# A change to a kernel

A Trainium2 kernel in Tile. Each change is traced through the code before it is run; then its result is given, and at the end why.

## The inputs

From the reference program:

~~~python
D_MODEL = 2048
BATCH = 1
SEQ = 512
DEPTH = 1
N_MIXERS = 2
N_HEADS = 16
HEAD_DIM = 128
N_KV_GROUPS = 4
HEADS_PER_GROUP = N_HEADS // N_KV_GROUPS
CMP_BLOCK = 32
CMP_STRIDE = 16
CMP_HIDDEN = 2 * HEAD_DIM
SEL_BLOCK = 64
SEL_TOPK = 16
WINDOW = 512
Q_BLOCK = 128
N_GATES = 3
KV_WIDTH = N_KV_GROUPS * HEAD_DIM
NSA_IN_COLS = N_HEADS * HEAD_DIM + 6 * KV_WIDTH + N_GATES * N_HEADS
REL_BUCKETS = 32
REL_MAX_DIST = 128
SSM_GROUP = 16
SSM_GROUPS = D_MODEL // SSM_GROUP
SSM_STATE = 64
D_FF = ((8 * D_MODEL + 2) // 3 + 255) // 256 * 256
N_NSA_LAYERS = (DEPTH + N_MIXERS - 1) // N_MIXERS
N_S5_LAYERS = DEPTH // N_MIXERS
RMS_EPS = 1e-6
NEG_INF = -1e30
FORCE_SCORE = 1e9
kernel_name = "nsa_s5_interleaved_hybrid"
_drawn_inputs = setup_inputs
def setup_inputs(seed: int = 0) -> dict:
    key = jax.random.key(seed)
    ks = jax.random.split(key, 32)
    def nrm(k, shape, scale):
        return jax.random.normal(k, shape, jnp.float32) * scale
    D, H, DH, G, N, C = D_MODEL, N_HEADS, HEAD_DIM, SSM_GROUPS, SSM_STATE, SSM_GROUP
    n_idx = jnp.arange(N, dtype=jnp.float32)
    return {
        "x": nrm(ks[0], (BATCH, SEQ, D), 1.0),
        "rel_bias": nrm(ks[1], (REL_BUCKETS, H), 0.2),
        "mix_norm_g": 1.0 + nrm(ks[2], (DEPTH, D), 0.02),
        "ffn_norm_g": 1.0 + nrm(ks[3], (DEPTH, D), 0.02),
        "final_norm_g": 1.0 + nrm(ks[4], (D,), 0.02),
        "nsa_w_in": nrm(ks[5], (N_NSA_LAYERS, D, NSA_IN_COLS), D ** -0.5),
        "nsa_w_out": nrm(ks[6], (N_NSA_LAYERS, H * DH, D), (H * DH) ** -0.5),
        "cmp_pos_k": nrm(ks[7], (N_NSA_LAYERS, CMP_BLOCK, DH), 0.1),
        "cmp_w1_k": nrm(ks[8], (N_NSA_LAYERS, CMP_BLOCK * DH, CMP_HIDDEN), (CMP_BLOCK * DH) ** -0.5),
        "cmp_w2_k": nrm(ks[9], (N_NSA_LAYERS, CMP_HIDDEN, DH), CMP_HIDDEN ** -0.5),
        "cmp_pos_v": nrm(ks[10], (N_NSA_LAYERS, CMP_BLOCK, DH), 0.1),
        "cmp_w1_v": nrm(ks[11], (N_NSA_LAYERS, CMP_BLOCK * DH, CMP_HIDDEN), (CMP_BLOCK * DH) ** -0.5),
        "cmp_w2_v": nrm(ks[12], (N_NSA_LAYERS, CMP_HIDDEN, DH), CMP_HIDDEN ** -0.5),
        "s5_A_re": -0.5 + nrm(ks[13], (N_S5_LAYERS, G, N), 0.01),
        "s5_A_im": math.pi * n_idx + nrm(ks[14], (N_S5_LAYERS, G, N), 0.01),
        "s5_log_dt": jax.random.uniform(ks[15], (N_S5_LAYERS, G), jnp.float32,
                                        math.log(1e-3), math.log(1e-1)),
        "s5_B_re": nrm(ks[16], (N_S5_LAYERS, G, N, C), (2 * C) ** -0.5),
        "s5_B_im": nrm(ks[17], (N_S5_LAYERS, G, N, C), (2 * C) ** -0.5),
        "s5_C_re": nrm(ks[18], (N_S5_LAYERS, G, C, N), (2 * N) ** -0.5),
        "s5_C_im": nrm(ks[19], (N_S5_LAYERS, G, C, N), (2 * N) ** -0.5),
        "s5_D": nrm(ks[20], (N_S5_LAYERS, D), 1.0),
        "s5_w_glu": nrm(ks[21], (N_S5_LAYERS, D, 2 * D), D ** -0.5),
        "ffn_w_in": nrm(ks[22], (DEPTH, D, 2 * D_FF), D ** -0.5),
        "ffn_w_out": nrm(ks[23], (DEPTH, D_FF, D), D_FF ** -0.5),
    }
def setup_inputs(seed=0):
    import zlib
    import numpy as np
    out = dict(_drawn_inputs(seed))
    spreads = {}
    factors = {'mix_norm_g': 8.0,
     'ffn_norm_g': 4.072,
     'final_norm_g': 8.207,
     'cmp_pos_k': 8.0,
     'cmp_pos_v': 8.0}
    for name, (base, spread) in spreads.items():
        noise = np.random.default_rng([zlib.crc32(name.encode()), seed]).standard_normal(out[name].shape)
        drawn = base * np.exp(spread * noise) if base else spread * noise
        out[name] = __import__('jax').numpy.asarray(drawn.astype(out[name].dtype))
    for name, factor in factors.items():
        out[name] = (out[name] * factor).astype(out[name].dtype)
    return out
~~~

## The kernel

This version passes the check below. Parts that the changes do not touch are left out, as marked.

~~~python
import math
from contextlib import ExitStack
import numpy as np
import concourse.bass as bass
import concourse.tile as tile
from concourse import mybir
from concourse._compat import with_exitstack
from concourse.masks import make_identity
F32 = mybir.dt.float32
F32R = mybir.dt.float32r
I32 = mybir.dt.int32
AF = mybir.ActivationFunctionType
OP = mybir.AluOpType
AX = mybir.AxisListType
PSUM = bass.MemoryType.PSUM
DRAM = bass.MemoryType.DRAM
S, D, H, DH, G, HPG = 512, 2048, 16, 128, 4, 4
NT, KC = S // 128, D // 128
WIN, DFF = 5168, 5632
NCMP, NB, MAXD = 31, 32, 128
EPS, NEG, SCALE = 1e-6, -1e30, DH ** -0.5
UL, CL = 640, 62
C_KC, C_VC, C_KS, C_VS, C_KW, C_VW, C_GL = (2048 + 512 * i for i in range(7))
RAW, CONV = 3, 4
N_SPILL = 4
NF = DFF // 128
N_PLAIN = 3
N_TAIL = 4
KEPT = (3, 8, 13, 17, 19)
SEVEN = [KEPT + x for x in ((5, 10, 15), (5, 10, 15, 0, 1, 2, 4)) + 2 * ((5, 10, 15, 0, 1, 2, 4, 6, 7),)]
ORDER = [tuple(range(22)),
         (3, 6, 5, 7, 0, 9, 8, 11, 10, 12, 1, 14, 13, 16, 2, 17, 15, 18, 4, 19, 20, 21),
         (5, 9, 3, 10, 11, 6, 12, 15, 8, 14, 0, 16, 13, 1, 18, 7, 17, 2, 19, 4, 20, 21),
         (5, 3, 10, 9, 15, 8, 0, 11, 1, 13, 2, 12, 4, 17, 6, 19, 7, 14, 16, 18, 20, 21)]
TP_GAP, HN_GAP = 40, 48
RESYNC = 14
SPREAD = 2560
def _bucket_onehot():
    def bucket(dist):
        n = np.maximum(dist, 0)
        f = np.float32
        big = (NB // 2 + (np.log(np.maximum(n, 1).astype(f) / f(NB // 2)) / f(math.log(MAXD / (NB // 2)))
                          * f(NB - NB // 2)).astype(np.int32))
        b = np.where(n < NB // 2, n, np.minimum(big, NB - 1))
        return np.where(dist >= 0, b, NB)
    b_idx, n_idx = np.meshgrid(np.arange(16), np.arange(CL), indexing="ij")
    dist = np.concatenate([511 - np.arange(UL), (465 + b_idx - 16 * n_idx).reshape(-1)])
    return (bucket(dist)[None, :] == np.arange(NB + 1)[:, None]).astype(np.float32)
def mat(t, row0, nk, col0, ncol, ld):
    return bass.AP(tensor=t.tensor, offset=t.offset + row0 * ld + col0,
                   ap=[[ld, 128], [128 * ld, nk], [1, ncol]])
class Weights:
    def __init__(self, nc, raw, conv, specs):
        self.nc, self.raw, self.conv, self.specs = nc, raw, conv, specs
        self.nd = self.ncv = self.nt = 0
        self.r, self.c, self.place, self.on_pool, self.low, self.sums = {}, {}, {}, set(), set(), {}
    def load(self):
        i = self.nd
        self.nd += 1
        nk, ncol, parts = self.specs[i]
        t = self.raw.tile([128, 1024], F32, name="raw")
        v = t[:, :nk * ncol].rearrange("p (k c) -> p k c", k=nk)
        for c0, c1, ap in parts:
            self.nc.sync.dma_start(v[:, :, c0:c1], ap)
        self.r[i] = v
    def split(self):
        i = self.ncv
        self.ncv += 1
        nk, ncol, _ = self.specs[i]
        if i in self.place:
            hi, lo = self.place.pop(i)
        else:
            c0 = 48 if i in self.low else 0
            hi = self.conv.tile([128, 1088], F32R, name="whi")[:, c0:]
            lo = self.conv.tile([128, 1088], F32R, name="wlo")[:, c0:]
        n = nk * ncol
        src = self.r.pop(i).rearrange("p k c -> p (k c)")
        rest = self.sums[i](src) if i in self.sums else None
        self.nc.scalar.activation(hi[:, :n], src, AF.Copy)
        eng = self.nc.gpsimd if i in self.on_pool else self.nc.vector
        eng.tensor_tensor(lo[:, :n], src, hi[:, :n].bitcast(F32), op=OP.subtract)
        self.c[i] = tuple(x[:, :n].rearrange("p (k c) -> p k c", k=nk) for x in (hi, lo))
        if rest:
            rest()
    def ahead(self, n):
        last = len(self.specs)
        while self.ncv < min(self.nt + n, last):
            if self.nd <= self.ncv:
                self.load()
            self.split()
        while self.nd < min(self.ncv + RAW, last):
            self.load()
    def take(self, ahead=2):
        self.ahead(ahead + 1)
        self.nt += 1
        return self.c.pop(self.nt - 1)
def granules(w_in, w1k, w1v, w_out, f_in, f_out):
    def cols(c0, n=256, k=4, kk=KC):
        return [(k, n, [(0, n, mat(w_in, 128 * k0, k, c0, n, WIN))]) for k0 in range(0, kk, k)]
    def two(ca, cb):
        return [(4, 256, [(0, 128, mat(w_in, 128 * k0, 4, ca, 128, WIN)),
                          (128, 256, mat(w_in, 128 * k0, 4, cb, 128, WIN))]) for k0 in range(0, KC, 4)]
    def mlp(w):
        return [(4, 256, [(0, 256, mat(w, 512 * i, 4, 0, 256, 256))]) for i in range(8)]
    def rows(w, ch, nk, c0, n):
        return (nk, n, [(0, n, mat(w, 128 * ch, nk, c0, n, D))])
    low = set()
    out = cols(C_KC) + cols(C_KC + 256) + cols(C_VC)
# ... lines 109 to 120 left out
    for g in range(G):
        out += cols(512 * g + 256)
        if g + 1 < G:
            c = 128 * (g + 1)
            out += two(C_KS + c, C_KW + c)
            low.update(range(len(out), len(out) + 4))
            out += two(C_VS + c, C_VW + c) + cols(512 * (g + 1))
    low.update(range(len(out), len(out) + 3 * N_SPILL))
    for cb in range(N_SPILL):
        out += [rows(w_out, 4 * i, 4, 256 * cb, 256) for i in range(3)]
    for cb in (2, 3):
        out += [rows(w_out, 2 * i, 2, 512 * cb, 512) for i in range(6)]
    marks = [len(out)]
    out += [rows(w_out, 12 + 2 * i, 2, 512 * cb, 512) for cb in range(4) for i in range(2)]
    for p in range(N_PLAIN):
        out += [(4, 256, [(0, 256, mat(f_in, 512 * i, 4, ffn_col(p), 256, 2 * DFF))]) for i in range(4)]
    return out, [rows(f_out, 2 * j, 2, 512 * b, 512) for b in range(4) for j in ORDER[b]], marks, low
def ffn_col(p):
    return 256 * (p // 2) + DFF * (p % 2)
@with_exitstack
def nsa_block(ctx: ExitStack, tc: tile.TileContext, x, rel_bias, mix_g, ffn_g, fin_g, w_in, w_out,
              pos_k, w1k, w2k, pos_v, w1v, w2v, f_in, f_out, onehot, out):
    nc = tc.nc
    mm, act, dve, pool = nc.tensor.matmul, nc.scalar.activation, nc.vector, nc.gpsimd
    ctx.enter_context(tc.manual_schedule())
    const = ctx.enter_context(tc.tile_pool(name="const", bufs=1))
    smallp = ctx.enter_context(tc.tile_pool(name="smallp", bufs=3))
    rawp = ctx.enter_context(tc.tile_pool(name="rawp", bufs=RAW))
    convp = ctx.enter_context(tc.tile_pool(name="convp", bufs=CONV))
    dram = ctx.enter_context(tc.tile_pool(name="dram", bufs=1, space=DRAM))
    front, early = ctx.enter_context(ExitStack()), ctx.enter_context(ExitStack())
    hnp = front.enter_context(tc.tile_pool(name="hnp", bufs=1))
    psx = early.enter_context(tc.tile_pool(name="psx", bufs=2, space=PSUM))
    specs, specs2, marks, low = granules(w_in, w1k, w1v, w_out, f_in, f_out)
    W = Weights(nc, rawp, convp, specs)
# ... lines 156 to 161 left out
    ident = const.tile([128, 128], F32, name="ident")
    make_identity(nc, ident)
    pool.memset(hnp.tile([128, HN_GAP], F32, name="hn_gap"), 0.0)
    hn_t = [hnp.tile([128, KC, S + 64], F32R, name=f"hn_{x}") for x in "hl"]
    hn_h, hn_l = (t[:, :, 16:16 + S] for t in hn_t)
    d_t = dram.tile([H, UL], F32, name="d_t")
    d_u = dram.tile([128, H * UL], F32, name="d_u")
    d_c = dram.tile([H, 16 * CL], F32, name="d_c")
    d_o = dram.tile([12, 2, 128, S], F32, name="d_o")
    d_h = dram.tile([S, 256 * N_SPILL], F32, name="d_h")
    d_r = dram.tile([NT, 128, D], F32, name="d_r")
    d_a = dram.tile([NF // 2, 128, 2 * S], F32, name="d_a")
    d_s = dram.tile([NF // 2, 2, 128, 1792], F32, name="d_s")
    def tok(t):
        return slice(128 * t, 128 * (t + 1))
    warm = const.tile([128, 1], F32, name="warm")
    epsc = const.tile([128, 1], F32, name="epsc")
    dve.memset(epsc, EPS)
    def rstd_steps(ss, y):
        a = smallp.tile([128, 1], F32, name="ms")
        b = smallp.tile([128, 1], F32, name="nt")
# ... lines 183 to 194 left out
    def rstd(ss):
        y = smallp.tile([128, 1], F32, name="rs")
        run(rstd_steps(ss, y))
        return y
    def scaled(src, y, gb, dst, n_pool):
        for j in range(4):
            c = slice(512 * j, 512 * (j + 1))
            if j < 4 - n_pool:
                dve.scalar_tensor_tensor(dst[:, c], src[:, c], y, gb[:, c], op0=OP.mult, op1=OP.mult)
            else:
                act(dst[:, c], src[:, c], AF.Copy, scale=y)
                pool.tensor_tensor(dst[:, c], dst[:, c], gb[:, c], op=OP.mult)
    def transposed(xn, js, tiles):
        ps = []
        for j, p in zip(js, tiles):
            p = p.rearrange("p (k c) -> p k c", k=4)
            for i in range(4):
                k = 4 * j + i
                nc.tensor.transpose(p[:, i], xn[:, 128 * k:128 * (k + 1)], ident)
            ps.append((slice(4 * j, 4 * j + 4), p))
        return ps
    def his(ps, t, to=None):
        for k, p in ps:
            act((to or (hn_h, hn_l))[0][:, k, tok(t)], p, AF.Copy)
    def los(ps, t, between=iter(()), to=None):
        h, l = to or (hn_h, hn_l)
        for k, p in ps:
            dve.tensor_tensor(l[:, k, tok(t)], p, h[:, k, tok(t)].bitcast(F32), op=OP.subtract)
            next(between, None)
            next(between, None)
    def turned(xn, js, t):
        ps = transposed(xn, js, [ps3.tile([128, 512], F32, name="pp") for _ in js])
        his(ps, t, n2_hl)
        los(ps, t, to=n2_hl)
    def three(o, ah, al, bh, bl, start, stop):
        mm(o, ah, bh, start=start, stop=False, skip_group_check=True)
        mm(o, ah, bl, start=False, stop=False, skip_group_check=True)
        mm(o, al, bh, start=False, stop=stop, skip_group_check=True)
    def ws(ps, gi, g, c0=0, c1=S, start=None, end=None, of=None):
        for u in range(2):
            cs = slice(128 * u, 128 * (u + 1))
            if end and gi == 3 and u:
                W.ahead(3)
            for k in range(4):
                kk = 4 * gi + k
                st = (kk == 0) if start is None else (start and kk == 0)
                three(ps[u][:, c0:c1], g[0][:, k, cs], g[1][:, k, cs],
                      *(x[:, kk, c0:c1] for x in of or (hn_h, hn_l)), st, kk == KC - 1)
                if end and gi == 3 and k == 3:
                    end(u)
                yield 650
    def run(gen):
        for _ in gen:
            pass
    def split_from(psum_ap, hi, lo, scale=None):
        if scale is None:
            act(hi, psum_ap, AF.Copy)
            dve.tensor_tensor(lo, psum_ap, hi.bitcast(F32), op=OP.subtract)
        else:
            act(hi, psum_ap, AF.Copy, scale=scale)
            dve.scalar_tensor_tensor(lo, psum_ap, scale, hi.bitcast(F32), op0=OP.mult, op1=OP.subtract)
    mixer = ctx.enter_context(ExitStack())
    keep = mixer.enter_context(tc.tile_pool(name="keep", bufs=1))
    qp = mixer.enter_context(tc.tile_pool(name="qp", bufs=3))
    gates = keep.tile([128, NT, H, 3], F32, name="gates")
    biasc = keep.tile([128, H, 55], F32, name="biasc")
    kcc_h = keep.tile([128, G, 32], F32R, name="kcc_h")
    kcc_l = keep.tile([128, G, 32], F32R, name="kcc_l")
    vcc = keep.tile([96, G, 128], F32R, name="vcc")
    KK, VV, Q = {}, {}, {}
    def kv_tiles(p, i):
        KK[i] = tuple(p.tile([128, 32 + 2 * S], F32R, name=f"k{i}{n}") for n in "hl")
        VV[i] = tuple(p.tile([128, NT, 256], F32R, name=f"v{i}{n}") for n in "hl")
    kv_tiles(keep, 0)
    def k_out(ps, i):
        kv = [k[:, 32:].rearrange("p (t b s) -> p b t s", b=2, s=128) for k in KK[i]]
        return lambda b: split_from(ps[b].rearrange("p (t s) -> p t s", s=128), kv[0][:, b], kv[1][:, b])
    def kc_out(g):
        for k, c in zip(KK[g % 2], (kcc_h, kcc_l)):
            act(k[:, :32], c[:, g].bitcast(F32), AF.Copy)
    def q_out(ps, h0):
        def end(u):
            Q[h0 + u] = tuple(qp.tile([128, S], F32R, name=f"q{n}") for n in "hl")
            split_from(ps[u], Q[h0 + u][0], Q[h0 + u][1], SCALE)
        return end
    with ExitStack() as st1:
        ps1 = st1.enter_context(tc.tile_pool(name="ps1", bufs=2, space=PSUM))
        turns = iter(range(1000))
        def proj_tiles(n=2):
            return [(ps1 if next(turns) % 4 > 1 else psx).tile([128, 512], F32, name="proj") for _ in range(n)]
        c0p = st1.enter_context(tc.tile_pool(name="c0p", bufs=1))
        posT = c0p.tile([128, 2, 32], F32, name="posT")
        pos = c0p.tile([32, 2, 128], F32, name="pos")
        tab = c0p.tile([H, UL + 16 * CL], F32, name="tab")
        with ExitStack() as st0:
            xp = st0.enter_context(tc.tile_pool(name="xp", bufs=1))
            xt = [xp.tile([128, D], F32, name=f"x{t}") for t in range(NT)]
            gb = xp.tile([128, D], F32, name="gb")
            junk = xp.tile([128, 1024], F32, name="junk")
            act(warm, epsc, AF.Sqrt)
            CUT = [(0, 1024, 1536, 2048)] + [(0, 1024, 2048)] * 3
            for t in range(NT):
                for c0, c1 in zip(CUT[t], CUT[t][1:]):
                    nc.sync.dma_start(xt[t][:, c0:c1], x[tok(t), c0:c1])
                if t:
                    W.load()
                else:
                    for i in range(2):
                        c = slice(1024 * i, 1024 * (i + 1))
                        nc.sync.dma_start(gb[:, c], mix_g[0:1, c].to_broadcast([128, 1024]))
            pool.dma_start(pos[:, 0], pos_k)
            pool.dma_start(pos[:, 1], pos_v)
            relt = xp.tile([NB + 1, H], F32, name="relt")
            oh = xp.tile([NB + 1, UL + 16 * CL], F32, name="oh")
            dve.memset(relt[NB:NB + 1, :], NEG)
            pool.dma_start(relt[:NB, :], rel_bias)
            pool.dma_start(oh, onehot)
            def squares(t, i):
                c0, c1 = CUT[t][i:i + 2]
                act(junk[:, :c1 - c0], xt[t][:, c0:c1], AF.Square, accum_out=ss[t][:, i:i + 1])
            ss = [xp.tile([128, len(CUT[t]) - 1], F32, name=f"ss{t}") for t in range(NT)]
            ys = [xp.tile([128, 1], F32, name=f"y{t}") for t in range(NT)]
            rs = [rstd_steps(ss[t], ys[t]) for t in range(NT)]
            def trs():
                return [ps1.tile([128, 512], F32, name=n) for n in ("tr", "mlp", "tr", "mlp")]
# ... lines 320 to 364 left out
            p = ps1.tile([128, 2, 32], F32, name="tr")
# ... lines 366 to 368 left out
            for c0, c1 in ((0, 512), (512, UL), (UL, UL + 496), (UL + 496, UL + 992)):
                p = ps1.tile([H, 512], F32, name="mlp" if c1 % 1024 == 512 or c1 == UL + 496 else "tr")
# ... lines 371 to 381 left out
        cp = st1.enter_context(tc.tile_pool(name="cp", bufs=1))
        blk_h = cp.tile([128, 32, G, 32], F32R, name="blk_h")
        blk_l = cp.tile([128, 32, G, 32], F32R, name="blk_l")
        kvT = cp.tile([128, G, S], F32, name="kvT")
        w2 = cp.tile([128, 2, 2, 128], F32, name="w2")
        hidT = cp.tile([128, 2, 128], F32, name="hidT")
# ... lines 388 to 391 left out
        def kv_out(ps, g0):
            return lambda u: act(kvT[:, g0 + u], ps[u], AF.Copy)
        def build_blk(i, g):
            f = cp.tile([128, 32, NCMP], F32, name="blkf", bufs=2)
            v = kvT[:, g].rearrange("p (c i) -> p i c", i=16)
            for a in range(2):
                dve.tensor_tensor(f[:, 16 * a:16 * a + 16], v[:, :, a:a + NCMP],
                                  posT[:, i, 16 * a:16 * a + 16].unsqueeze(2).to_broadcast([128, 16, NCMP]),
                                  op=OP.add)
            act(blk_h[:, :, g, :NCMP], f, AF.Copy)
            dve.tensor_tensor(blk_l[:, :, g, :NCMP], f, blk_h[:, :, g, :NCMP].bitcast(F32), op=OP.subtract)
        def mlp1(ps, gi, g):
            for k in range(4):
                i = 4 * gi + k
                three(ps, blk_h[:, i].rearrange("p g c -> p (g c)"), blk_l[:, i].rearrange("p g c -> p (g c)"),
                      g[0][:, k], g[1][:, k], i == 0, i == 31)
        def gelu(ps):
            h = cp.tile([128, 256], F32, name="hid")
            t = cp.tile([128, 256], F32, name="hidt")
            act(h, ps, AF.Copy)
            dve.tensor_mul(t, h, h)
            dve.tensor_scalar(t, t, 0.044715, 1.0, op0=OP.mult, op1=OP.add)
            dve.tensor_mul(t, t, h)
            act(t, t, AF.Tanh, scale=math.sqrt(2.0 / math.pi))
            dve.tensor_scalar(h, h, 0.5, None, op0=OP.mult)
            dve.scalar_tensor_tensor(h, t, 1.0, h, op0=OP.add, op1=OP.mult)
            return h
        def hid_T(h):
            p = ps1.tile([128, 2, 128], F32, name="tr")
            for j in range(2):
                nc.tensor.transpose(p[:, j], h[:, 128 * j:128 * (j + 1)], ident)
            act(hidT, p, AF.Copy)
# ... lines 424 to 435 left out
        ps, hk = proj_tiles(), ps1.tile([128, 256], F32, name="mlp")
# ... lines 437 to 448 left out
        ps, hv = proj_tiles(4), ps1.tile([128, 256], F32, name="mlp")
        ge = cp.tile([128, NT, 3, H], F32, name="ge")
        for i in range(8):
# ... lines 452 to 461 left out
            if i == 1:
                p = ps1.tile([128, 128], F32, name="tr")
# ... lines 464 to 473 left out
        rowm = cp.tile([128, 1], F32, name="rowm")
# ... lines 475 to 490 left out
        p = ps1.tile([96, G, 128], F32, name="tr")
# ... lines 492 to 497 left out
    with ExitStack() as st2:
        ap_ = st2.enter_context(tc.tile_pool(name="ap", bufs=2))
        ps2 = st2.enter_context(tc.tile_pool(name="ps2", bufs=2, space=PSUM))
        kv_tiles(ap_, 1)
        P = [ap_.tile([128, 96 + 256 * (t + 1)], F32, name=f"p{t}", bufs=1) for t in range(NT)]
        CX = [ap_.tile([128, 32], F32, name=f"cx{t}", bufs=1) for t in range(NT)]
# ... lines 504 to 506 left out
        def stage_tile():
            return ap_.tile([128, 1024], F32, name="stage", bufs=1)
        def proj2():
            return [psx.tile([128, 512], F32, name="proj") for _ in range(2)]
        def qpair(h0):
            ps = proj2()
            end = q_out(ps, h0)
            for i in range(4):
                yield from ws(ps, i, W.take(), end=end)
                if h0 == H - 2 and i < 3:
                    reload_o(i)
            done["n"] += 1
            yield None
        def kpair(g):
            ps = proj2()
            end = k_out(ps, g % 2)
            for i in range(4):
                yield from ws(ps, i, W.take(), end=end)
            kc_out(g)
            done["n"] += 1
            yield None
# ... lines 528 to 545 left out
        def reload_o(i):
            for part, t in enumerate((hn_h, hn_l)):
                nc.sync.dma_start(t[:, 4 * i:4 * i + 4].bitcast(F32),
                                  d_o[4 * i:4 * i + 4, part].rearrange("h p s -> p h s"))
# ... lines 550 to 571 left out
        def dense():
            for g in range(G):
                yield from qpair(4 * g + 2)
                if g + 1 < G:
                    yield from kpair(g + 1)
                    yield from vpair(g + 1)
                    yield from qpair(4 * g + 4)
            for cb in range(N_SPILL):
                yield from partial(cb)
        stream = dense()
        STEPS = 12
        def pump(h, step):
            at = h + (step + 4) / STEPS
            goal = 20800 * min(at, 13) + 18300 * max(at - 13, 0)
            while done["ns"] < goal:
                c = next(stream, None)
                if c is None:
                    return
                done["ns"] += c
        def drain_to(n):
            while done["n"] < n:
                c = next(stream, "end")
                if c == "end":
                    return
                done["ns"] += c or 0
        TB, HS = {}, {}
        sc = ps2.tile([128, 3, 512], F32, name="s", bufs=1).rearrange("p a c -> p (a c)")
        def load_bias(h):
            if h < H:
                TB[h] = ap_.tile([128, S], F32, name="tb", bufs=1)
                nc.sync.dma_start(TB[h], bass.AP(tensor=d_u.tensor, offset=d_u.offset + h * UL + 127,
                                                 ap=[[H * UL - 1, 128], [1, S]]))
        def offs(t):
            n = 128 * (t + 1)
            return n, (96, 96 + n)
        def scores(h, t):
            g, (n, off) = h // HPG, offs(t)
            (qh, ql), (kh, kl) = Q[h], KK[g % 2]
            if t == NT - 1:
                HS[h] = dict(
                    mx=ap_.tile([128, NT, 3], F32, name="mx"), sm=ap_.tile([128, NT, 3], F32, name="sm"))
# ... lines 613 to 629 left out
        def finish(h, t):
            r = HS[h]["sm"][:, t]
            dve.reciprocal(r, r)
            dve.tensor_mul(r, r, gates[:, t, h])
            for i, p in enumerate(HS[h].pop(t)):
                o = p
                if not i:
                    o = P[t][:, :96].rearrange("p (n c) -> p n c", n=3)[:, :, :NCMP]
                    p = p.unsqueeze(1).to_broadcast([128, 3, NCMP])
                dve.tensor_scalar(o, p, r[:, i:i + 1], None, op0=OP.mult)
        def turn(h, b, kt):
            pt = ps2.tile([128, 512], F32, name="pt")
            n = S - 128 * kt
            th = ap_.tile([128, 512], F32R, name="pth")
            tl = ap_.tile([128, 512], F32R, name="ptl")
# ... lines 645 to 654 left out
        def values(h, b, kt):
            s, g = HS[h], h // HPG
            first = "o" not in s
            if first:
                s["o"] = ps2.tile([128, 512], F32, name="o", bufs=1)
            th, tl = s.pop(("t", b, kt))
            o = s["o"][:, 128 * kt:]
            if b < 0:
                mm(o, vcc[:, g], th, start=first, stop=True, skip_group_check=True)
            else:
                vh, vl = (v[:, kt, 128 * b:128 * (b + 1)] for v in VV[g % 2])
                three(o, vh, vl, th, tl, first, False)
        def head_out(h):
            o = HS[h]["o"]
            if h < 12:
                f = [ap_.tile([128, S], F32R, name=f"of{i}", bufs=1) for i in range(2)]
                split_from(o, *f)
                for i in range(2):
                    nc.sync.dma_start(d_o[h, i], f[i].bitcast(F32))
            else:
                split_from(o, hn_h[:, h], hn_l[:, h])
            del HS[h]
# ... lines 677 to 715 left out
    accp = resid.enter_context(tc.tile_pool(name="accp", bufs=1))
    ps3 = early.enter_context(tc.tile_pool(name="ps3", bufs=4, space=PSUM))
    acc = accp.tile([128, NT, D], F32, name="acc")
    spill = 256 * N_SPILL
    nc.sync.dma_start(acc[:, :, spill:], x[:, spill:].rearrange("(t p) c -> p t c", p=128))
    nc.sync.dma_start(acc[:, :, :spill], d_h.rearrange("(t p) c -> p t c", p=128))
    def add(t, cb, p):
        a = acc[:, t, 512 * cb:512 * (cb + 1)]
        dve.tensor_tensor(a, a, p, op=OP.add)
    def tokmajor(po, w, lhs, first, last, t):
        for k in range(2):
            lh, ll = lhs(k)
            three(po, lh[:, tok(t)], ll[:, tok(t)], w[0][:, k], w[1][:, k], first and k == 0, last and k == 1)
    def out_tiles():
        return [psx.tile([128, 512], F32, name="proj") for _ in range(2)] + [
            ps3.tile([128, 512], F32, name="po", bufs=2) for _ in range(2)]
    def heads(i):
        return lambda k: (hn_h[:, 2 * i + k], hn_l[:, 2 * i + k])
    with tc.tile_pool(name="n2", bufs=1) as n2:
        act(warm, epsc, AF.Sqrt)
        gb2 = n2.tile([128, D], F32, name="gb2")
        nc.scalar.dma_start(gb2, ffn_g[0:1, :].to_broadcast([128, D]))
        xn = n2.tile([128, D + 16], F32, name="xn")
        wr_h = n2.tile([128, 6, 1024], F32R, name="wr_h")
        wr_l = n2.tile([128, 6, 1024], F32R, name="wr_l")
# ... lines 741 to 752 left out
        for t in range(NT):
            ss = smallp.tile([128, 4], F32, name="ss4")
            po = out_tiles()
            for cb in range(4):
                for i in range(2):
                    if t == 0:
                        w8.append(W.take(7 - len(w8)))
                    tokmajor(po[cb], w8[2 * cb + i], heads(6 + i), i == 0, i == 1, t)
                add(t, cb, po[cb])
                if cb == 3:
                    pool.dma_start(d_r[t], acc[:, t])
                if t and cb in (1, 2):
                    turned(xn, (2 * cb - 2, 2 * cb - 1), t - 1)
                junk = ps3.tile([128, 512], F32, name="pp")
                act(junk, acc[:, t, 512 * cb:512 * (cb + 1)], AF.Square, accum_out=ss[:, cb:cb + 1])
            scaled(acc[:, t], rstd(ss), gb2, xn, 1)
            W.ahead(min(t, 2))
        pa = [ps3.tile([128, 512], F32, name="pp") for _ in range(2)]
# ... lines 771 to 779 left out
    sp = front.enter_context(tc.tile_pool(name="sp", bufs=1))
    s_h = [sp.tile([128, KC // 2, 256], F32R, name=f"s{i}h") for i in range(3)]
    s_l = [sp.tile([128, KC // 2, 256], F32R, name=f"s{i}l") for i in range(3)]
    tp = ctx.enter_context(tc.tile_pool(name="tp", bufs=2, side="right"))
    ep = front.enter_context(tc.tile_pool(name="ep", bufs=2, side="right"))
    T1, T2 = slice(0, 256), slice(256, 512)
    def f32(t):
        return t.bitcast(F32)
    def sub(o, a, b):
        dve.tensor_tensor(o, a, b, op=OP.subtract)
    def plus(o, a, b):
        dve.tensor_tensor(o, a, b, op=OP.add)
    S4 = {}
    def sums(tmp):
        def flat(t):
            return t[:, :1024].rearrange("p (k c) -> p k c", k=4)
        a21, s4 = (flat(tp.tile([128, 1600], F32, name="thi")) for _ in range(2))
        s1, a11 = (flat(tp.tile([128, 1600], F32, name="tlo")) for _ in range(2))
        for u in range(2):
            a12 = s4 if u else tmp.tile([128, 4, 256], F32, name="s4")
            k = [slice(8 * u, 8 * u + 4), slice(8 * u + 4, 8 * u + 8)]
            o = slice(4 * u, 4 * u + 4)
            def quarter(t, half, c):
                plus(t, f32(hn_h[:, k[half], c]), f32(hn_l[:, k[half], c]))
            def parts(i, t):
                act(s_h[i][:, o], t, AF.Copy)
                yield
                sub(s_l[i][:, o], t, f32(s_h[i][:, o]))
            quarter(a21, 0, T2)
            yield
            quarter(s1, 1, T2)
            yield
            plus(s1, s1, a21)
            yield from parts(0, s1)
            yield
            quarter(a11, 0, T1)
            yield
            quarter(a12, 1, T1)
            yield
            sub(a21, a11, a21)
            yield from parts(2, a21)
            yield
            sub(s1, s1, a11)
            yield from parts(1, s1)
            yield
            sub(a12, a12, s1)
            S4[u] = a12
            yield
    E = {}
    def gate_out(p):
        return E[p][:, :4].rearrange("p a c -> p (a c)")
    def plain_out(p, ps):
        E[p] = ep.tile([128, 6, 256], F32, name="E")
        for u in range(2):
            o = gate_out(p)[:, 512 * u:512 * (u + 1)]
            if p % 2:
                dve.tensor_tensor(o, gate_out(p - 1)[:, 512 * u:512 * (u + 1)], ps[u], op=OP.mult)
            else:
                act(o, ps[u], AF.Silu)
        if p % 2:
            keep_a(p)
    def keep_a(p):
        pool.dma_start(d_a[p // 2], gate_out(p))
        del E[p], E[p - 1]
    n_raw = [0]
    raws, prod = {}, {}
    def load_unit(q):
        p, u = N_PLAIN + q // 2, q % 2
        v = []
        for i in range(2):
            n_raw[0] += 1
            t = (tp.tile([128, 1024], F32, name="rawx", bufs=1) if n_raw[0] % 4 == 0 else
                 rawp.tile([128, 1024], F32, name="raw"))
            v.append(t.rearrange("p (k c) -> p k c", k=4))
            nc.sync.dma_start(v[i], mat(f_in, 128 * (8 * u + 4 * i), 4, ffn_col(p), 256, 2 * DFF))
        raws[q] = v
    def split_unit(q):
        ra, rb = raws.pop(q)
        b11, b12, b21, b22 = ra[:, :, :128], ra[:, :, 128:], rb[:, :, :128], rb[:, :, 128:]
        ttf = tp.tile([128, 1536], F32, name="tt", bufs=1)
        tt = ttf.rearrange("p (n k c) -> p n k c", n=3, k=4)
        sub(tt[:, 0], b22, b12)
        sub(b12, b12, b11)
        plus(tt[:, 1], tt[:, 0], b11)
        sub(tt[:, 2], b21, tt[:, 1])
        out = []
        for r in (ra, rb):
            r = r.rearrange("p k c -> p (k c)")
            h, l = (convp.tile([128, 1088], F32R, name=f"w{n}")[:, :1024] for n in ("hi", "lo"))
            act(h, r, AF.Copy)
            sub(l, r, f32(h))
            out.append([x.rearrange("p (k c) -> p k c", k=4) for x in (h, l)])
        c0 = 0 if q % RESYNC else 32
        h, l = (tp.tile([128, 1600], F32R, name=f"t{n}")[:, c0:c0 + 1536] for n in ("hi", "lo"))
        act(h, ttf, AF.Copy)
        sub(l, ttf, f32(h))
        t3, t2, t4 = ([x.rearrange("p (n k c) -> p n k c", n=3, k=4)[:, n] for x in (h, l)] for n in range(3))
        def cols(x, c):
            return [y[:, :, 128 * c:128 * (c + 1)] for y in x]
# ... lines 879 to 881 left out
    HOME = dict(p1=(0, 0), p4=(0, 1), p2=(1, 0), p6=(1, 1), p5=(2, 0), p3=(2, 1), p7=(3, 0))
    def products(q):
        p, u = q // 2, q % 2
        if not u:
            banks[p] = [pf.tile([128, 512], F32, name=f"f{i}").rearrange("p (a c) -> p a c", a=2)
                        for i in range(4)]
        order = ("p1", "p5", "p2", "p3", "p7", "p6", "p4") if p else ("p1", "p5", "p2", "p7", "p6", "p4", "p3")
        for n in order:
# ... lines 890 to 892 left out
            for k in range(4):
# ... lines 894 to 898 left out
                else:
                    i = ("p5", "p6", "p7").index(n)
                    a = [x[:, ks] for x in (s_h[i], s_l[i])]
                three(o, bh[:, k], bl[:, k], *a, u == 0 and k == 0 and n in ("p1", "p2", "p5", "p7"),
                      u == 1 and k == 3)
        del prod[q]
    def merge(p):
        A, B, C, F = banks.pop(p)
        p += N_PLAIN
        e = E[p] = ep.tile([128, 6, 256], F32, name="E")
        def both(x):
            return x.unsqueeze(1).to_broadcast([128, 2, 256])
        act(e[:, 1], A[:, 0], AF.Copy)
        plus(e[:, 0:5:4], both(e[:, 1]), B)
        plus(e[:, 5], e[:, 4], F[:, 0])
# ... lines 914 to 921 left out
    NQ = 2 * (2 * NF // 2 - N_PLAIN)
    with tc.tile_pool(name="tmp", bufs=1) as tmp:
        todo = sums(tmp)
        def some(n):
            for _ in range(n):
                next(todo, None)
        for i in range(4):
            run(ws(pa, i, gs[i], 256, 512, start=False, of=n2_hl))
            W.ahead(min(i + 1, 3))
            some(1 if i < 3 else 2)
        for p in range(N_PLAIN):
            if p:
                pa = [ps3.tile([128, 512], F32, name="pp") for _ in range(2)]
# ... lines 935 to 946 left out
        for u in range(2):
            k = slice(8 * u, 8 * u + 4)
            act(hn_h[:, k, T2], S4[u], AF.Copy)
            sub(hn_l[:, k, T2], S4[u], f32(hn_h[:, k, T2]))
    early.close()
    pf = ctx.enter_context(tc.tile_pool(name="pf", bufs=2, space=PSUM))
    W2 = Weights(nc, rawp, convp, specs2)
    pool.memset(tp.tile([128, TP_GAP], F32, name="gap", bufs=1), 0.0)
    seq = [(b, j) for b in range(4) for j in ORDER[b]]
    NU = len(seq)
    a_raw, a_hl, seven, passing = {}, {}, {}, []
    held, free = {}, {"rawx": -1, "tt": -1}
    for n, (b, j) in enumerate(seq):
        home = "tt"
        if j not in SEVEN[b]:
            home = min(free, key=free.get)
            held[n] = home, free[home]
        free[home] = n
    def load_a(m):
        for n, (home, after) in held.items():
            if after == m:
                t = tp.tile([128, 1024 if home == "rawx" else 1536], F32, name=home, bufs=1)
                a_raw[n] = t[:, :2 * S]
                nc.sync.dma_start(a_raw[n], d_a[seq[n][1]])
    def split_a(n):
        if n in held:
            if n >= NU - N_TAIL:
                h, l = (asl.tile([128, 1792], F32R, name=f"a{x}")[:, 48:48 + 2 * S] for x in "hl")
            else:
                h, l = (tp.tile([128, 1600], F32R, name=f"t{x}")[:, :2 * S] for x in ("hi", "lo"))
            act(h, a_raw[n], AF.Copy)
            sub(l, a_raw.pop(n), f32(h))
            a_hl[n] = h, l
        elif n < NU:
            a_hl[n] = seven[seq[n][1]] if seq[n][1] in KEPT else passing.pop(0)
        load_a(n)
    t_hl = {}
    def weight_sums(n):
        def first(r):
            b11, b12, b21, b22 = (r[:, 256 * i:256 * (i + 1)] for i in range(4))
            ttf = tp.tile([128, 1536], F32, name="tt", bufs=1)[:, :768]
            c0 = 0 if n and seq[n - 1][1] in SEVEN[seq[n - 1][0]] else 32
            tt = ttf.rearrange("p (n c) -> p n c", n=3)
            sub(tt[:, 0], b22, b12)
            sub(b12, b12, b11)
            plus(tt[:, 1], tt[:, 0], b11)
            sub(tt[:, 2], b21, tt[:, 1])
            def rest():
                h, l = (tp.tile([128, 1600], F32R, name=f"t{x}")[:, c0:c0 + 768] for x in ("hi", "lo"))
                act(h, ttf, AF.Copy)
                sub(l, ttf, f32(h))
                t_hl[n] = [x.rearrange("p (n c) -> p n c", n=3) for x in (h, l)]
            return rest
        return first
    for n, (b, j) in enumerate(seq):
        if j in SEVEN[b]:
            W2.sums[n] = weight_sums(n)
    for q in range(NQ):
# ... lines 1005 to 1017 left out
    late = ctx.enter_context(tc.tile_pool(name="late", bufs=1))
    acc = late.tile([128, NT, D], F32, name="acc")
    late.tile([128, 16], F32, name="late_gap")
    asl = ctx.enter_context(tc.tile_pool(name="asl", bufs=len(KEPT)))
    ast = ctx.enter_context(tc.tile_pool(name="ast", bufs=2))
    late2 = ctx.enter_context(tc.tile_pool(name="late2", bufs=1))
    ss = [late2.tile([128, 4], F32, name=f"sf{t}") for t in range(NT)]
    scratch = acc[:, :, 1536:]
    forms = [n for n, (b, j) in enumerate(seq) if j in SEVEN[b] and (not b or j not in SEVEN[b - 1])]
    visits = [n for n, (b, j) in enumerate(seq) if j in SEVEN[b] and j not in KEPT]
    def load_form(i):
        if i < len(forms):
            nc.sync.dma_start(scratch[:, :2], d_a[seq[forms[i]][1]].rearrange("p (n c) -> p n c", n=2))
        else:
            pool.dma_start(scratch, d_r[:, :, 1536:].rearrange("t p c -> p t c"))
    def form(j):
        a, m = scratch[:, :2], scratch[:, 2:]
        a11, a21, a12, a22 = a[:, 0, :256], a[:, 0, 256:], a[:, 1, :256], a[:, 1, 256:]
        s1, s3, s2, s4 = m[:, 0, :256], m[:, 0, 256:], m[:, 1, :256], m[:, 1, 256:]
        h, l = ((asl if j in KEPT else ast).tile([128, 1792], F32R, name=f"a{x}") for x in "hl")
        plus(s1, a21, a22)
        sub(s3, a11, a21)
        sub(s2, s1, a11)
        sub(s4, a12, s2)
        for c0, c1, src in ((0, 256, a11), (256, 768, a[:, 1]), (768, 1792, m)):
            oh, ol = h[:, c0:c1], l[:, c0:c1]
            if c1 - c0 == 1024:
                oh, ol = (x.rearrange("p (n c) -> p n c", n=2) for x in (oh, ol))
            act(oh, src, AF.Copy)
            sub(ol, src, f32(oh))
        if j not in KEPT:
            for i, x in enumerate((h, l)):
                pool.dma_start(d_s[j, i], x.bitcast(F32))
        keep_seven(j, h, l)
    def keep_seven(j, h, l):
        x = [x.rearrange("p (n c) -> p n c", n=7) for x in (h, l)]
        if j in KEPT:
            seven[j] = x
        else:
            passing.append(x)
    n_visit = [0]
    def load_seven(n):
        while n_visit[0] < len(visits):
            v = visits[n_visit[0]]
            if v in forms or sum(x > n for x in visits[:n_visit[0]]) >= 2:
                break
            h, l = (ast.tile([128, 1792], F32R, name=f"a{x}") for x in "hl")
            for i, x in enumerate((h, l)):
                pool.dma_start(x.bitcast(F32), d_s[seq[v][1], i])
            keep_seven(seq[v][1], h, l)
            n_visit[0] += 1
    pool.dma_start(acc[:, :, :1536], d_r[:, :, :1536].rearrange("t p c -> p t c"))
    load_form(0)
    def prepare(n):
        if n in forms:
            form(seq[n][1])
            load_form(forms.index(n) + 1)
            n_visit[0] += n in visits
    def plain_tile(n, w, t, first, last):
        for k in range(2):
            ah, al = (x[:, S * k:S * (k + 1)][:, tok(t)] for x in a_hl[n])
            three(po[t], ah, al, w[0][:, k], w[1][:, k], first and k == 0, last and k == 1)
    L = dict(p1=0, p2=1, p4=2, p5=3, p7=4, p6=5, p3=6)
    def seven_unit(n, w, first):
        b = [[x[:, i, 256 * c:256 * (c + 1)] for x in w] for i in range(2) for c in range(2)]
        th, tl = t_hl.pop(n)
        right = dict(p1=b[0], p5=b[1], p2=b[2], p3=b[3], p7=(th[:, 0], tl[:, 0]), p6=(th[:, 1], tl[:, 1]),
                     p4=(th[:, 2], tl[:, 2]))
        for name in ("p7", "p6", "p1", "p5", "p2", "p3", "p4"):
            for u in range(2):
                if name in qs:
                    o, new = qs[name][:, 256 * u:256 * (u + 1)], seq[n][1] == first and u == 0
                else:
                    o = po[2 * (name == "p4") + u][:, 256 * (name == "p3"):][:, :256]
                    new = not started and name != "p3"
                lh, ll = (x[:, L[name], 128 * u:128 * (u + 1)] for x in a_hl[n])
                three(o, lh, ll, *right[name], new, False)
    def merge_sums(b):
        c = slice(512 * b, 512 * b + 256), slice(512 * b + 256, 512 * b + 512)
        m = late2.tile([128, 1024], F32, name="m")
        u2, u3 = m[:, :512], m[:, 512:]
        def halves(x):
            return x.rearrange("p (u c) -> p u c", u=2)
        act(u3, qs["p1"], AF.Copy)
        plus(u2, u3, qs["p6"])
        plus(acc[:, :2, c[0]], acc[:, :2, c[0]], halves(u3))
        plus(u3, u2, qs["p7"])
        plus(acc[:, 2:, c[0]], acc[:, 2:, c[0]], halves(u3))
        mm2 = m.rearrange("p (a c) -> p a c", a=2)
        plus(mm2, mm2, qs["p5"].unsqueeze(1).to_broadcast([128, 2, 512]))
        plus(acc[:, :, c[1]], acc[:, :, c[1]], m.rearrange("p (t c) -> p t c", t=4))
    def ready(b):
        c = slice(512 * b, 512 * (b + 1))
        gf = late2.tile([128, 512], F32, name="gf")
        pool.dma_start(gf, fin_g[None, c].to_broadcast([128, 512]))
        yield
        for t in range(NT):
            junk = late2.tile([128, 1024], F32, name="m")[:, :512]
            act(junk, acc[:, t, c], AF.Square, accum_out=ss[t][:, b:b + 1])
            dve.tensor_tensor(acc[:, t, c], acc[:, t, c], gf, op=OP.mult)
            yield
    w8, todo = [], iter(())
    n, na = 0, 1
    for b in range(4):
        units = ORDER[b][:-N_TAIL] if b == 3 else ORDER[b]
        po = [pf.tile([128, 512], F32, name=f"f{i}") for i in range(4)]
        qs = {x: pf.tile([128, 512], F32, name=f"f{i}") for i, x in enumerate(("p1", "p5", "p6", "p7"))}
        first7 = next(j for j in units if j in SEVEN[b])
        last7 = [j for j in units if j in SEVEN[b]][-1]
        started = False
        for i, j in enumerate(units):
            left = len(units) - 1 - i if b == 3 else 9
            prepare(n + 1)
            w = W2.take(max(1, 3 - left))
            while na <= n + 1 + max(0, 2 - left):
                split_a(na)
                na += 1
            if j in SEVEN[b]:
                seven_unit(n, w, first7)
            else:
                for t in range(NT):
                    plain_tile(n, w, t, not started, b < 3 and i == len(units) - 1)
            started = True
            if j == last7:
                merge_sums(b)
            load_seven(n)
            if i >= 2:
                next(todo, None)
            n += 1
        if b < 3:
            for t in range(NT):
                add(t, b, po[t])
            todo = ready(b)
    c = slice(1536, 2048)
    gf = late2.tile([128, 512], F32, name="gf")
    pool.dma_start(gf, fin_g[None, c].to_broadcast([128, 512]))
    act(warm, epsc, AF.Sqrt)
    for t in range(NT):
        for i in range(N_TAIL):
            if t == 0:
                w8.append(W2.take(N_TAIL - 1 - i))
                if na < NU:
                    split_a(na)
                    na += 1
            plain_tile(n + i, w8[i], t, False, i == N_TAIL - 1)
        add(t, 3, po[t])
        act(po[t], acc[:, t, c], AF.Square, accum_out=ss[t][:, 3:4])
        dve.tensor_tensor(acc[:, t, c], acc[:, t, c], gf, op=OP.mult)
        y = rstd(ss[t])
        for cb in range(4):
            c4 = slice(512 * cb, 512 * (cb + 1))
            src = acc[:, t, c4]
            if cb % 2:
                act(src, src, AF.Copy, scale=y)
            else:
                dve.tensor_scalar(src, src, y, None, op0=OP.mult)
            (nc.scalar if cb % 2 else nc.sync).dma_start(out[tok(t), c4], src)
_INS = ["x", "rel_bias", "mix_norm_g", "ffn_norm_g", "final_norm_g", "nsa_w_in", "nsa_w_out",
        "cmp_pos_k", "cmp_w1_k", "cmp_w2_k", "cmp_pos_v", "cmp_w1_v", "cmp_w2_v", "ffn_w_in", "ffn_w_out"]
_FLAT = {"x", "nsa_w_in", "nsa_w_out", "cmp_pos_k", "cmp_w1_k", "cmp_w2_k", "cmp_pos_v", "cmp_w1_v",
         "cmp_w2_v", "ffn_w_in", "ffn_w_out"}
def kernel(**inputs):
# ... lines 1180 to 1183 left out
    def give(name, a):
        arrays[name] = a
        args.append(nc.dram_tensor(name, a.shape, mybir.dt.from_np(a.dtype), kind="ExternalInput").ap())
# ... lines 1187 to 1190 left out
    args.append(nc.dram_tensor("out_0", (1, S, D), F32, kind="ExternalOutput").ap()[0])
# ... lines 1192 to 1196 left out
~~~

## The check

Each version is built for the chip and then run in the instruction-level simulator with its race detector on. The run must end, and the outputs must be finite and agree with the reference within bounds. A version can fail by a data race, a semaphore race, a deadlock, NaN or inf, wrong values, a read of memory that it has not written, or a refusal by the build. The simulator fills memory that was never written with NaN and refuses most reads of bytes that still belong to an earlier tile. Tile gives a tile its slot at its first write; tiles of one tag take their slots in the order in which the code first writes them, while other ready work may be reordered; a deadlock over slots is found when the kernel is built.

## Change 1, to the kernel above

~~~diff
--- before.py
+++ after.py
@@ -26,12 +26,12 @@
 NF = DFF // 128
 N_PLAIN = 3
 N_TAIL = 4
-KEPT = (3, 8, 13, 17, 19)
-SEVEN = [KEPT + x for x in ((5, 10, 15), (5, 10, 15, 0, 1, 2, 4)) + 2 * ((5, 10, 15, 0, 1, 2, 4, 6, 7),)]
+KEPT = (3, 8, 13, 16, 18)
+SEVEN = [KEPT + x for x in ((6, 11), (6, 11, 0, 1, 2, 4)) + 2 * ((6, 11, 0, 1, 2, 4, 5, 7),)]
 ORDER = [tuple(range(22)),
-         (3, 6, 5, 7, 0, 9, 8, 11, 10, 12, 1, 14, 13, 16, 2, 17, 15, 18, 4, 19, 20, 21),
-         (5, 9, 3, 10, 11, 6, 12, 15, 8, 14, 0, 16, 13, 1, 18, 7, 17, 2, 19, 4, 20, 21),
-         (5, 3, 10, 9, 15, 8, 0, 11, 1, 13, 2, 12, 4, 17, 6, 19, 7, 14, 16, 18, 20, 21)]
+         (3, 5, 6, 7, 0, 9, 8, 10, 1, 12, 11, 13, 14, 2, 16, 15, 17, 4, 18, 19, 20, 21),
+         (6, 9, 3, 11, 10, 5, 8, 12, 0, 13, 14, 1, 15, 7, 16, 2, 17, 18, 4, 19, 20, 21),
+         (6, 9, 3, 11, 10, 0, 8, 1, 12, 2, 13, 4, 14, 5, 16, 7, 18, 15, 17, 19, 20, 21)]
 TP_GAP, HN_GAP = 40, 48
 RESYNC = 14
 SPREAD = 2560
@@ -1022,40 +1022,56 @@
     ast = ctx.enter_context(tc.tile_pool(name="ast", bufs=2))
     late2 = ctx.enter_context(tc.tile_pool(name="late2", bufs=1))
     ss = [late2.tile([128, 4], F32, name=f"sf{t}") for t in range(NT)]
-    scratch = acc[:, :, 1536:]
+    n_visit = [0]
+    scratch = [acc[:, :, 1024:1536], acc[:, :, 1536:]]
     forms = [n for n, (b, j) in enumerate(seq) if j in SEVEN[b] and (not b or j not in SEVEN[b - 1])]
     visits = [n for n, (b, j) in enumerate(seq) if j in SEVEN[b] and j not in KEPT]
+    n_early = sum(n < 2 * len(ORDER[0]) for n in forms)
+    form_raw = [scratch[i % 2 if i < n_early else 1] for i in range(len(forms))]
+    def load_residual(c):
+        pool.dma_start(acc[:, :, c], d_r[:, :, c].rearrange("t p c -> p t c"))
     def load_form(i):
-        if i < len(forms):
-            nc.sync.dma_start(scratch[:, :2], d_a[seq[forms[i]][1]].rearrange("p (n c) -> p n c", n=2))
-        else:
-            pool.dma_start(scratch, d_r[:, :, 1536:].rearrange("t p c -> p t c"))
-    def form(j):
-        a, m = scratch[:, :2], scratch[:, 2:]
+        nc.sync.dma_start(form_raw[i][:, :2], d_a[seq[forms[i]][1]].rearrange("p (n c) -> p n c", n=2))
+    def form(i):
+        j = seq[forms[i]][1]
+        a, m = form_raw[i][:, :2], form_raw[i][:, 2:]
         a11, a21, a12, a22 = a[:, 0, :256], a[:, 0, 256:], a[:, 1, :256], a[:, 1, 256:]
         s1, s3, s2, s4 = m[:, 0, :256], m[:, 0, 256:], m[:, 1, :256], m[:, 1, 256:]
         h, l = ((asl if j in KEPT else ast).tile([128, 1792], F32R, name=f"a{x}") for x in "hl")
+        if forms[i] in visits:
+            n_visit[0] += 1
+        keep_seven(j, h, l)
+        parts = [(h[:, :256], l[:, :256], a11), (h[:, 256:768], l[:, 256:768], a[:, 1]),
+                 tuple(x[:, 768:].rearrange("p (n c) -> p n c", n=2) for x in (h, l)) + (m,)]
         plus(s1, a21, a22)
         sub(s3, a11, a21)
         sub(s2, s1, a11)
         sub(s4, a12, s2)
-        for c0, c1, src in ((0, 256, a11), (256, 768, a[:, 1]), (768, 1792, m)):
-            oh, ol = h[:, c0:c1], l[:, c0:c1]
-            if c1 - c0 == 1024:
-                oh, ol = (x.rearrange("p (n c) -> p n c", n=2) for x in (oh, ol))
+        for oh, _, src in parts[:2]:
             act(oh, src, AF.Copy)
+        yield
+        for oh, ol, src in parts[:2]:
             sub(ol, src, f32(oh))
+        act(parts[2][0], m, AF.Copy)
+        yield
+        sub(parts[2][1], m, f32(parts[2][0]))
         if j not in KEPT:
-            for i, x in enumerate((h, l)):
-                pool.dma_start(d_s[j, i], x.bitcast(F32))
-        keep_seven(j, h, l)
+            for k, x in enumerate((h, l)):
+                pool.dma_start(d_s[j, k], x.bitcast(F32))
+        later = [k for k in range(i + 1, len(forms)) if form_raw[k] is form_raw[i]]
+        if later:
+            load_form(later[0])
+        if i + 1 == n_early:
+            load_residual(slice(1024, 1536))
+        if i + 1 == len(forms):
+            load_residual(slice(1536, 2048))
+        yield
     def keep_seven(j, h, l):
         x = [x.rearrange("p (n c) -> p n c", n=7) for x in (h, l)]
         if j in KEPT:
             seven[j] = x
         else:
             passing.append(x)
-    n_visit = [0]
     def load_seven(n):
         while n_visit[0] < len(visits):
             v = visits[n_visit[0]]
@@ -1066,13 +1082,10 @@
                 pool.dma_start(x.bitcast(F32), d_s[seq[v][1], i])
             keep_seven(seq[v][1], h, l)
             n_visit[0] += 1
-    pool.dma_start(acc[:, :, :1536], d_r[:, :, :1536].rearrange("t p c -> p t c"))
+    load_residual(slice(0, 1024))
     load_form(0)
-    def prepare(n):
-        if n in forms:
-            form(seq[n][1])
-            load_form(forms.index(n) + 1)
-            n_visit[0] += n in visits
+    load_form(1)
+    forming = {n: form(i) for i, n in enumerate(forms)}
     def plain_tile(n, w, t, first, last):
         for k in range(2):
             ah, al = (x[:, S * k:S * (k + 1)][:, tok(t)] for x in a_hl[n])
@@ -1092,7 +1105,7 @@
                     new = not started and name != "p3"
                 lh, ll = (x[:, L[name], 128 * u:128 * (u + 1)] for x in a_hl[n])
                 three(o, lh, ll, *right[name], new, False)
-    def merge_sums(b):
+    def merge_sums(b, qs):
         c = slice(512 * b, 512 * b + 256), slice(512 * b + 256, 512 * b + 512)
         m = late2.tile([128, 1024], F32, name="m")
         u2, u3 = m[:, :512], m[:, 512:]
@@ -1117,7 +1130,7 @@
             dve.tensor_tensor(acc[:, t, c], acc[:, t, c], gf, op=OP.mult)
             yield
     w8, todo = [], iter(())
-    n, na = 0, 1
+    n, na, pending = 0, 1, None
     for b in range(4):
         units = ORDER[b][:-N_TAIL] if b == 3 else ORDER[b]
         po = [pf.tile([128, 512], F32, name=f"f{i}") for i in range(4)]
@@ -1127,11 +1140,15 @@
         started = False
         for i, j in enumerate(units):
             left = len(units) - 1 - i if b == 3 else 9
-            prepare(n + 1)
             w = W2.take(max(1, 3 - left))
             while na <= n + 1 + max(0, 2 - left):
                 split_a(na)
                 na += 1
+            if pending is not None:
+                merge_sums(*pending)
+                pending = None
+            for k in (1, 2, 3, 4):
+                next(forming.get(n + k, iter(())), None)
             if j in SEVEN[b]:
                 seven_unit(n, w, first7)
             else:
@@ -1139,9 +1156,9 @@
                     plain_tile(n, w, t, not started, b < 3 and i == len(units) - 1)
             started = True
             if j == last7:
-                merge_sums(b)
+                pending = b, qs
             load_seven(n)
-            if i >= 2:
+            if i >= 4:
                 next(todo, None)
             n += 1
         if b < 3:
~~~

### Trace

1. The hunks in order.
 - `KEPT`, `SEVEN`, `ORDER`: which units use seven products, and their order. These feed pools `asl`, `ast`, `tp` and the homes `rawx`/`tt`.
 - `scratch` becomes two column ranges of `acc`. New: `n_early`, `form_raw`, `load_residual`.
 - `form` becomes a generator in three stages, touching `scratch`, the `ah`/`al` tiles, `d_s`, `passing` and `n_visit`.
 - The first residual load shrinks to 1024 columns, two forms are preloaded, and `forming` replaces `prepare`.
 - `merge_sums` takes `qs` and is delayed by `pending`.
 - The loop advances forms for n+1 to n+4, and `ready` starts at `i >= 4`.

2. The tables. Each new `ORDER` row holds all of 0..21 once. The last four entries are (18,)19,20,21-like plain units: block 3 ends 17,19,20,21, none in `SEVEN[3]`. The last unit of blocks 0 to 2 is 21, a plain one, so the `stop` in `plain_tile` is still reached. `SEVEN` has 7, 11, 13 and 13 members, each row containing the row before, as `j not in SEVEN[b - 1]` needs.

3. Forms, computed: n = 3,6,8,11,13,16,18 in block 0; 26,30,35,39 in block 1; 49,57 in block 2. That is 13. `n_early` counts n < 44, so 11. `form_raw` alternates scratch 0,1 for i = 0..10 (i=10 in scratch 0) and gives scratch 1 to i = 11 and 12.

4. Is each scratch loaded before its form and free when reloaded? `load_form(0)` and `load_form(1)` start both. Form i runs stages at steps f-4, f-3, f-2; f=3 runs them at steps 0,1,2 through k=3,2,1. Stage 3 ends with `load_form(later[0])`, after the last `sub(parts[2][1], m, ...)`. Form 3 reloads scratch 0 at step 2 and form 8 starts at step 4. Form 6 reloads scratch 1 at step 4 and form 11 starts at step 7. In the middle, form 26 (i=7, steps 22-24) hands scratch 1 to 35 (i=9), which starts at step 31. Form 35 at step 33 has `later` = [11, 12] and loads form 49. Form 49 loads 57 at step 47, and 57 starts at step 53. The DMA after reads of the same `acc` bytes is ordered by Tile's tracking, so this closes.

5. Residuals. Columns 0..1023 load at once. Form i=10 (f=39) calls `load_residual(slice(1024, 1536))` at step 37; block 2's first use of those columns is its merge at step 63. Form 12 calls the load of 1536..2047 at step 55; block 3's merge is at step 83. Every `acc` byte is loaded before its first add.

6. Can `split_a` ask for a tile not yet registered? Step n runs `split_a(n+1)` before the forms advance. `keep_seven` now sits in stage 1, at f-4 (step 0 for f=3), while `split_a(f)` is at step f-1. For f=3, stage 3 comes after `split_a(3)` in step 2, but that call only takes a view. The matmuls in step 3 read after the writes, so they are ordered.

7. Is `passing` still in visit order? Visits: 6,11 | 24,26,30,32,35,39 | 44,47,49,52,55,57,59,62 | 66,69,71,73,75,77,79,81. `n_visit` when each form starts: step 2, 0 → 6; step 7, 1 → 11, then `load_seven(7)` adds 24; step 22, 3 → 26; step 26, 4 → 30, then 32 is loaded; step 31, 6 → 35; step 35, 7 → 39, then 44; step 39 loads 47; step 45, 10 → 49; step 47 loads 52; step 49 loads 55; step 53, 13 → 57. Each start finds its own visit next. The list is [11,24] at step 10, where 11 is popped, and [30,32] at step 29, where 30 is popped. The order holds.

8. Does `ast` with two slots deadlock? Stage 1 at f-4 wants an `ah` slot. Step 26 (form 30) comes before unit 26's matmuls: live are 26 and the new 30, since 24 finished at step 24. Step 31: 32 and 35. Step 35: 35 and 39; the load of 44 follows unit 35. Step 45: 47 and 49. Step 53: 55 and 57. Never more than two.

9. `al` is first written in stage 2, so its order differs from `ah`. At step 7 `al` for 24 is loaded, at step 8 `al` for 11 is written, then at step 23 `al` for 26. Would 26 have to wait for 24, read at step 24? Slots come from a free pool, and 11's is free. Even a wait on unit 24 would not cycle: its weights were split at step 23's `take(1)`, ahead of that `sub` in vector order, and so were its sums. The cases at steps 27/32 and 36/46 are alike. This closes without a cycle.

10. `d_s` traffic: j=6 is stored at step 4 and loaded at step 7; j=11 stored at 9, loaded at 26; j=5 stored at 47 and loaded only for visit 79. The Trainium skill's DMA page says a DMA that reads what an earlier DMA wrote needs a wait on the earlier one's completion; here the DRAM tile's dependencies supply it through Tile.

11. `asl` has 5 slots. The five kept forms fill them. `split_a(84)` comes at step 82 (left = 1) and takes the slot of 3, last used at step 68. At step 83, 85 and 86 take those of 8 (72) and 13 (76). 87 takes 16's (80). Unit 18 is read at step 82 and keeps its own slot until then. This closes.

12. Homes `tt`/`rawx`. Usually `W2.take(1)` splits weight n+1 at step n, before `split_a(n+1)`. A held tile in `tt` for m is loaded at `split_a(after)`, with no seven unit between `after` and m. For the new plain unit 5: `rawx` last used by 4, `tt` by 3, so it sits in `tt`, loaded at step 2 after weight 3's `rest()`, read at step 4; weight 6's sums come at step 5. At the end, `take(2)` at step 82 and `take(3)` at step 83 reach only plain units. `thi`/`tlo` carry one tile per unit before the four tail units, two live at a time.

13. Pending merge. Last seven units: n = 18, 40, 62, 82; merges are emitted at 19, 41, 63, 83. Is the last flushed? 82 is i=16, and i=17 (unit 15) still belongs to `units`, so yes. `qs` is passed, so its tiles are the right block's. The merge reads them before the next block's `qs` is first written, and releases a slot per `f` tag in time.

14. PSUM flags. Block 1 starts with 3 and blocks 2 and 3 with 6, all seven units: `started` is False, p2 starts `po[u]`, p3 follows it in the other half with no start, p4 starts `po[2+u]`. The Trainium skill's PSUM page says a start clears the whole bank's bits and a later matmul without it overwrites clear columns, so the untouched halves are safe.

15. `ready(b)` needs five advances from i=4, done by i=8, before `m` is wanted by a merge at i ≥ 16. Its `acc` columns have had merge and adds.

16. Shapes: `parts[2]` pairs [128,2,512] views of h and l with `m` [128,2,512]; the others are [128,256] and [128,512]. All are SBUF operands on scalar and vector. No pool grows. The hidden start-up lines (1005 to 1017) load units 0, 1 and 2, whose homes are unchanged.

17. Precision: one fewer seven unit per block, so the rounding cannot grow notably.

18. No fault was found. The riskiest new access is the early `ast` write four steps ahead of its unit; it is closed by `sum(x > n for x in visits[:n_visit[0]]) >= 2` together with the spacing of the forms in `ORDER`. One correction to step 2: block 3's tail is exactly 17,19,20,21, and 18 is a main unit. The forecast is a pass.

Verdict before the run: it passes the check (chance of passing: 86 in 100).

### Result

The version passed the check.

## Why change 1 passed

A near version read memory that it had not written, or went out of bounds:

~~~text
RuntimeError: Attempt to read data for sbuf tensor al_17924 (id: 1716) accessed memory that's potentially conflicting with
  - hn_l_85 (line 165, id: 9)
~~~

From that version to this one:

~~~diff
--- before.py
+++ after.py
@@ -1148,7 +1148,6 @@
                 merge_sums(*pending)
                 pending = None
-            for k in (2, 3, 4):
-                if n + k in forming:
-                    next(forming[n + k])
+            for k in (1, 2, 3, 4):
+                next(forming.get(n + k, iter(())), None)
             if j in SEVEN[b]:
                 seven_unit(n, w, first7)
~~~

`form` is split into three stages that must all run before the matmuls of their unit. A form normally gets them at f-4, f-3 and f-2, but the loop starts at step 0, so unit 3 gets k=3 at step 0, k=2 at step 1, and its third stage only through k=1 at step 2. `for k in (1, 2, 3, 4):` keeps this right. For later forms, the k=1 call finds the generator finished in effect, and `next(..., None)` absorbs the end.

The near version's `for k in (2, 3, 4):` gives unit 3 two stages. `sub(parts[2][1], m, f32(parts[2][0]))` never runs, so columns 768 to 1791 of its `al` stay unwritten. Its first product, p7, reads `al` at 1024. The message shows a read of an `al` tile whose bytes are still `hn_l`'s. It does not name the unit; unit 3 is the likely one, being the only form cut short. The skipped stage also held `load_form(later[0])`, the reload for unit 8 (not run). The deciding rule, that bytes of an earlier tile may not be read before they are written, comes from the message and the stated check.

On a chip. No chip run of this version is shown, and a pass in the simulator leaves that open.

The trace in hindsight. The forecast was right. Step 4 decided it: "f=3 runs them at steps 0,1,2 through k=3,2,1", the count that the near version breaks; step 6 places the third stage before unit 3's matmuls. Step 18 ranked the early `ast` write as riskiest, while the near run points to the k=1 advance. Step 2's "(18,)19,20,21-like" is false: block 3 ends 17,19,20,21, as step 18 corrected. The recounted forms, visits, slots and merge steps otherwise agree. Step 17 rested on a guess about rounding, and step 16 partly on left-out lines. The pass settles the slot-deadlock doubt of steps 8 and 9, at the build, and, for the simulator, the DRAM ordering of step 10 and the rounding doubt of step 17.

To carry over. When a preparation routine becomes a generator advanced a stage per loop trip, count the advances that the earliest consumer gets from trip 0, and check that they cover every stage before its first read.
